# A change to a kernel

A Trainium2 kernel in Tile. Each change is traced through the code before it is run; then its result is given, and at the end why.

## The inputs

From the reference program:

~~~python
D_MODEL = 1024
BATCH = 1
SEQ = 1024
DEPTH = 2
N_META = 16
CHUNK = 64
N_PAD = (-N_META) % CHUNK
DN_HEADS = 4
DN_HEAD_DIM = 128
DN_WIDTH = DN_HEADS * DN_HEAD_DIM
SC_GROUPS = 4
SC_WIDTH = D_MODEL - DN_WIDTH
MIX_WIDTH = DN_WIDTH + SC_WIDTH
DN_CONV = 3
SC_CONV = 3
D_FF = ((-(-8 * D_MODEL // 3) + 255) // 256) * 256
RMS_EPS = 1e-6
L2_EPS = 1e-6
IN_SIZES = (3 * DN_WIDTH, DN_WIDTH, 2 * DN_HEADS, 2 * DN_HEADS, SC_WIDTH, SC_WIDTH, SC_WIDTH)
IN_WIDTH = 4 * DN_WIDTH + 4 * DN_HEADS + 3 * SC_WIDTH
kernel_name = "hymba_gdn_shortconv_encoder"
_drawn_inputs = setup_inputs
def setup_inputs(seed: int = 0) -> dict:
    key = jax.random.key(seed)
    ks = jax.random.split(key, 16)
    f32 = jnp.float32
    x = jax.random.normal(ks[0], (BATCH, SEQ, D_MODEL), f32)
    meta_tokens = jax.random.normal(ks[1], (N_META, D_MODEL), f32)
    norm1_w = 1.0 + 0.01 * jax.random.normal(ks[2], (DEPTH, D_MODEL), f32)
    w_in = jax.random.normal(ks[3], (DEPTH, D_MODEL, IN_WIDTH), f32) * D_MODEL ** -0.5
    conv_qkv_w = jax.random.normal(ks[4], (DEPTH, DN_CONV, 3 * DN_WIDTH), f32) * DN_CONV ** -0.5
    a_log = jnp.log(jax.random.uniform(ks[5], (DEPTH, 2, DN_HEADS), f32, minval=1.0, maxval=16.0))
    dt = jnp.exp(jax.random.uniform(ks[6], (DEPTH, 2, DN_HEADS), f32,
                                    minval=math.log(1e-3), maxval=math.log(1e-1)))
    dt_bias = dt + jnp.log(-jnp.expm1(-dt))
    dn_norm_w = 1.0 + 0.01 * jax.random.normal(ks[7], (DEPTH, DN_HEAD_DIM), f32)
    sc_conv_w = jax.random.normal(ks[8], (DEPTH, SC_CONV, SC_WIDTH), f32) * SC_CONV ** -0.5
    w_out = jax.random.normal(ks[9], (DEPTH, MIX_WIDTH, D_MODEL), f32) * MIX_WIDTH ** -0.5
    norm2_w = 1.0 + 0.01 * jax.random.normal(ks[10], (DEPTH, D_MODEL), f32)
    w_gate_up = jax.random.normal(ks[11], (DEPTH, D_MODEL, 2 * D_FF), f32) * D_MODEL ** -0.5
    w_down = jax.random.normal(ks[12], (DEPTH, D_FF, D_MODEL), f32) * D_FF ** -0.5
    final_norm_w = 1.0 + 0.01 * jax.random.normal(ks[13], (D_MODEL,), f32)
    return {"x": x, "meta_tokens": meta_tokens, "norm1_w": norm1_w, "w_in": w_in,
            "conv_qkv_w": conv_qkv_w, "a_log": a_log, "dt_bias": dt_bias,
            "dn_norm_w": dn_norm_w, "sc_conv_w": sc_conv_w, "w_out": w_out,
            "norm2_w": norm2_w, "w_gate_up": w_gate_up, "w_down": w_down,
            "final_norm_w": final_norm_w}
def setup_inputs(seed=0):
    import zlib
    import numpy as np
    out = dict(_drawn_inputs(seed))
    spreads = {}
    factors = {'meta_tokens': 2.865,
     'norm1_w': 3.116,
     'dn_norm_w': 8.0,
     'norm2_w': 6.153,
     'final_norm_w': 5.486}
    for name, (base, spread) in spreads.items():
        noise = np.random.default_rng([zlib.crc32(name.encode()), seed]).standard_normal(out[name].shape)
        drawn = base * np.exp(spread * noise) if base else spread * noise
        out[name] = __import__('jax').numpy.asarray(drawn.astype(out[name].dtype))
    for name, factor in factors.items():
        out[name] = (out[name] * factor).astype(out[name].dtype)
    return out
~~~

## The kernel

This version passes the check below. Parts that the changes do not touch are left out, as marked.

~~~python
from contextlib import ExitStack
import concourse.bass as bass
import concourse.tile as tile
from concourse import mybir
from concourse._compat import with_exitstack
F32 = mybir.dt.float32
F32R = mybir.dt.float32r
BF16 = mybir.dt.bfloat16
AF = mybir.ActivationFunctionType
ALU = mybir.AluOpType
DEPTH = 2
D = 1024
KT = 8
NMETA = 16
L = 1040
H = 4
HD = 128
FT = 22
# ... lines 19 to 32 left out
def trunk(ctx: ExitStack, tc: tile.TileContext, xT, w_in, w_ba, w_out, w_gu, w_dn,
          par_d, alog_d, dtb_d, cst_d, eye_d, out):
    nc = tc.nc
    sb = ctx.enter_context(tc.tile_pool(name="sb", bufs=1))
# ... lines 37 to 45 left out
    def row(tag, dt=F32, bufs=1):
        return sb.tile([128, L], dt, tag=tag, bufs=bufs, name=nm(tag))
    def t2k(tag):
        return sb.tile([128, 4, 128], F32, tag="ck2", bufs=5, name=nm(tag))
# ... lines 50 to 68 left out
    mm = nc.tensor.matmul
    act = nc.scalar.activation
    tt = nc.vector.tensor_tensor
    stt = nc.vector.scalar_tensor_tensor
    ts = nc.vector.tensor_scalar
    ptt = nc.gpsimd.tensor_tensor
    dma = nc.sync.dma_start
    adma = nc.scalar.dma_start
# ... lines 77 to 79 left out
    ones = sb.tile([128, 128], F32, name="ones")
    nc.vector.memset(ones, 1.0)
    epsc = sb.tile([128, 1], F32, name="epsc")
    act(out=epsc, in_=ones[:, 0:1], func=AF.Copy, scale=EPS)
# ... lines 84 to 118 left out
    def dense(ws, xs, chunks, evac, pool=None, order=None):
        K = len(xs)
        banks = {}
        def part(c, ks):
# ... lines 123 to 130 left out
            for k in ks:
                (wh, wl), (xh, xl) = ws[k], xs[k]
                seen[0] += 1
                mm(ps[:, :n], wh, xh[:, n0:n1], start=(seen[0] == 1), stop=False)
                mm(ps[:, :n], wh, xl[:, n0:n1], start=False, stop=False)
                last_mm[0] = mm(ps[:, :n], wl, xh[:, n0:n1], start=False, stop=(seen[0] == K))
# ... lines 137 to 164 left out
    def split_scaled(h, wcol, xh, xl):
        act(out=xh, in_=h, func=AF.Copy, scale=wcol)
        return stt(out=xl, in0=h, scalar=wcol, in1=xh.bitcast(F32), op0=ALU.mult, op1=ALU.subtract)
    def add_sq(h, ss, first, add=nc.vector.tensor_tensor, dve=False, prev=None):
        if first:
# ... lines 170 to 177 left out
    cols = {}
    def finish_rstd(ss, chunks):
        for j, (n0, n1) in enumerate(chunks):
            n = n1 - n0
            ps = bank("abb"[j])
            mm(ps[:, :n], ones, ss[:, n0:n1], start=True, stop=True)
            act(out=ss[:, n0:n1], in_=ps[:, :n], func=AF.Sqrt, scale=1.0 / D, bias=cols["eps"])
            nc.vector.reciprocal(out=ss[:, n0:n1], in_=ss[:, n0:n1])
    def finish_bc(ss, n0, n1, dst, ps=None, r=None):
        e = (n1 - n0) // 4
        sums = ps is None
        ps = bank("a") if sums else ps
        for j in range(4 if sums else 0):
            mm(ps[32 * j:32 * j + 32, 0:e], ones[:, 0:32], ss[:, n0 + e * j:n0 + e * j + e], start=True, stop=True, skip_group_check=True)
        r = (c4k("r") if r is None else r)[:, 0:e]
        act(out=r, in_=ps[:, 0:e], func=AF.Sqrt, scale=1.0 / D, bias=cols["eps"])
        nc.vector.reciprocal(out=r, in_=r)
# ... lines 195 to 199 left out
    S = [(("a0", "a1", "a2"), "a3"), (("b0", "b1", "b2"), "b3")]
# ... lines 201 to 212 left out
    for _ in range(11):
        mm(pw[:, 0:128], ones, ones, start=True, stop=True)
# ... lines 215 to 218 left out
    for j, (n0, n1) in enumerate(FULL):
# ... lines 220 to 228 left out
        if j == 0:
            hi, lo = (p1t[:, r, 0:1024].rearrange("p (k m) -> p k m", k=8) for r in (1, 2))
            for k0 in (0, 4):
                wsplit(w_in[0, 5, :, k0:k0 + 4, :], hi[:, k0:k0 + 4, :], lo[:, k0:k0 + 4, :], t2k("rw"))
# ... lines 233 to 236 left out
    def first_sums():
        for i in range(4):
# ... lines 239 to 245 left out
            for j in range(4):
                mm(fps[32 * j:32 * j + 32, 0:260], ones[:, 0:32], sqs[i][:, 260 * j:260 * j + 260], start=(i == 0), stop=(i == 3), skip_group_check=True)
        finish_bc(ss, 0, L, dram.tile([4, 260], F32, name=nm("rsd")), fps)
# ... lines 249 to 259 left out
    tt(out=sel2, in0=ident[:, 0:16], in1=ident[:, 32:48], op=ALU.add)
    for j in (2, 3):
        tt(out=sel2, in0=sel2, in1=ident[:, 32 * j:32 * j + 16], op=ALU.add)
    dma(misc, cst_d[:, C_MISC:C_MISC + 1])
    mask16 = misc[:, 0:1]
    cols["eps"] = epsc
# ... lines 266 to 270 left out
    for l in range(DEPTH):
# ... lines 272 to 294 left out
        def conv(src, dst, wc, prev=None, o=0):
            after(act(out=dst[:, o:L], in_=src[:, o:L], func=AF.Copy, scale=pcol(wc + 1)), prev)
# ... lines 297 to 319 left out
        def gate_rows():
            for (n0, n1) in FULL:
                ps = pacc()
                for k in range(KT):
                    j = k % 4
                    mm(ps[32 * j:32 * j + 32, :n1 - n0], wb[:, k, :], hrows[k][:, n0:n1], start=(k < 4), stop=(k > 3), skip_group_check=True)
                act(out=bat[:, n0:n1], in_=ps[:, :n1 - n0], func=AF.Copy)
        def gates():
            tt(out=bat, in0=bat, in1=rstd, op=ALU.mult)
            ps = bank("b")
            for c in range(9):
                s0 = 0 if c == 0 else 16 + 128 * (c - 1)
                mm(ps[:, c * 16:(c + 1) * 16], bat[:, s0:s0 + 128], sel2, start=True, stop=True)
# ... lines 333 to 338 left out
            sv = [scr[:, 144 * i:144 * i + 144] for i in range(4)]
            psv = ps[:, 0:144].rearrange("p (c q e) -> p c q e", c=9, q=2)
            for d in range(2):
                tt(out=sv[0][:, 36 * d:36 * d + 36].rearrange("p (c h) -> p c h", c=9), in0=psv[:, :, 1, 4 * d:4 * d + 4],
                   in1=dtb[:, l, 4 * d:4 * d + 4].unsqueeze(1).to_broadcast([128, 9, 4]), op=ALU.add)
                ts(out=sv[0][:, 72 + 36 * d:108 + 36 * d].rearrange("p (c h) -> p c h", c=9), in0=psv[:, :, 0, 4 * d:4 * d + 4], scalar1=-1.0, scalar2=None, op0=ALU.mult)
            act(out=sv[1], in_=sv[0], func=AF.Abs)
            act(out=sv[1], in_=sv[1], func=AF.Exp, scale=-1.0)
            ts(out=sv[2], in0=sv[1], scalar1=2.0, scalar2=None, op0=ALU.add)
            nc.vector.reciprocal(out=sv[2], in_=sv[2])
            tt(out=sv[1], in0=sv[1], in1=sv[2], op=ALU.mult)
            tt(out=sv[2], in0=sv[1], in1=sv[1], op=ALU.mult)
            ts(out=sv[3], in0=sv[2], scalar1=1.0 / 17.0, scalar2=None, op0=ALU.mult)
            for q in (15, 13, 11, 9, 7, 5, 3):
                stt(out=sv[3], in0=sv[3], scalar=1.0 / q, in1=sv[2], op0=ALU.add, op1=ALU.mult)
            stt(out=sv[3], in0=sv[3], scalar=1.0, in1=sv[1], op0=ALU.add, op1=ALU.mult)
            ts(out=sv[0], in0=sv[0], scalar1=0.0, scalar2=None, op0=ALU.max)
            stt(out=sv[0], in0=sv[3], scalar=2.0, in1=sv[0], op0=ALU.mult, op1=ALU.add)
# ... lines 357 to 359 left out
            for d in range(2):
                tt(out=g[:, d], in0=sv[0][:, 36 * d:36 * d + 36].rearrange("p (c h) -> p c h", c=9),
# ... lines 362 to 364 left out
            for d in range(2):
                mm(psG[:, 36 * d:36 * d + 36], (utri, ltri)[d], fl(g)[:, 36 * d:36 * d + 36], start=True, stop=True)
            mm(psG[:, 72:144], ones, fl(g), start=True, stop=True)
# ... lines 368 to 374 left out
            tt(out=fl(nGb), in0=fl(negG), in1=sv[0][:, 72:144], op=ALU.subtract)
# ... lines 376 to 386 left out
        def normalise(dst, l2, r):
            r4 = row(Y[1] + "f")[:, 0:260]
            act(out=r4, in_=l2[:, 0:260], func=AF.Sqrt, scale=1.0, bias=epsc)
            nc.vector.reciprocal(out=r4, in_=r4)
# ... lines 391 to 396 left out
        def k_out(c, prev):
# ... lines 398 to 403 left out
            kt = t2k("kt")
            act(out=kt[0:n].rearrange("p a b -> p (a b)"), in_=ps[0:n], func=AF.Copy)
            adma(vkd[c, 0:n, 1, :], kt[0:n].rearrange("p a b -> p (a b)"))
# ... lines 407 to 427 left out
        def chunk_g(c):
# ... lines 429 to 437 left out
            adma(gr[0:n, 0:nd, :, 0:n], gd[c, 0:nd, :, 0:n].partition_broadcast(n))
# ... lines 439 to 441 left out
            act(out=gr[0:n, 0:nd, :, 0:n], in_=gr[0:n, 0:nd, :, 0:n], func=AF.Exp, scale=-1.0)
            if c > 0:
                adma(dtd[c].rearrange("d p x -> p d x"), gr.rearrange("p d h i -> p d (h i)"))
            elif not last:
                for d in ds:
                    adma(dtd[c, d].rearrange("p (h i) -> p h i", h=4)[0:n, :, 0:n], gr[0:n, d, :, 0:n])
        def chunk_p(c):
            n, s0 = span(c)
            kk = bank("b").rearrange("p (h i) -> p h i", h=4)
            for h in range(H):
                end = mm(kk[:, h, 0:n], KTt[:, h, s0:s0 + 128], KTt[:, h, s0:s0 + n], start=True, stop=True)
                if h == 0:
                    after(end, last_mm[0])
            k_out(c, end)
            for d in (dirs0 if c == 0 else (0, 1)):
                gr = ptm[c % 4][:, d]
                P0 = t2k("p0")[0:16, :, 0:16] if c == 0 else None
                dst = P0 if c == 0 else Pv[d][:, 4 * c - 4:4 * c, :]
                tt(out=dst, in0=kk[0:n, :, 0:n], in1=gr[0:n, :, 0:n], op=ALU.mult)
                if c == 0:
                    dma(m0d[d, 0].rearrange("h j i -> j h i"), P0)
                    def meta(d=d):
                        mt = t2k("mt").rearrange("p a b -> p (a b)")[0:4].rearrange("p (w a b) -> p w a b", w=2, a=16)
                        Wm, Zm = mt[:, 0], mt[:, 1]
                        Tm = t2k("mt").rearrange("p a b -> p (a b)")[0:4, 0:256].rearrange("p (a b) -> p a b", a=16)
                        dma(Wm, m0d[d, 0])
                        dma(Zm, eye_d[0:4, :, :][:, 0:16, 0:16])
                        for s in (range(15, 0, -1) if d == 0 else range(0, 15)):
                            r0, r1, a0, a1 = (0, s, s, 16) if d == 0 else (s + 1, 16, 0, s + 1)
                            sh = [4, r1 - r0, a1 - a0]
                            ptt(out=Tm[:, r0:r1, a0:a1], in0=Wm[:, r0:r1, s:s + 1].to_broadcast(sh), in1=Zm[:, s:s + 1, a0:a1].to_broadcast(sh), op=ALU.mult)
                            ptt(out=Zm[:, r0:r1, a0:a1], in0=Zm[:, r0:r1, a0:a1], in1=Tm[:, r0:r1, a0:a1], op=ALU.subtract)
# ... lines 474 to 478 left out
        def chunk_a0():
            qk = bank("b")
            low(lambda: [mm(qk[32 * h:32 * h + 32, 0:16], KTt[:, h, 0:32], QT[:, h, 0:16], start=True, stop=True, skip_group_check=True) for h in range(H)])
            for d in range(2):
                dt_ = t2k("dt")[:, 0, 0:16]
# ... lines 484 to 486 left out
        def chunk_a(c):
# ... lines 488 to 491 left out
            low(lambda: [mm(qk[0:n, h, 0:n], KTt[:, h, s0:s0 + n], QT[:, h, s0:s0 + n], start=True, stop=True) for h in range(H)])
            for d in (0, 1):
                dt_ = t2k("dt")
# ... lines 495 to 522 left out
        def invert():
# ... lines 524 to 526 left out
            def turn_back(d):
                rows, cols = (Xi[:, d], Xi[:, d].rearrange("p i c -> p c i"))[::1 - 2 * d]
                after(nc.vector.transpose(out=XB[d].rearrange("p q c -> p c q"), in_=cols), evacs[-1])
# ... lines 530 to 544 left out
            kw = dict(start=True, stop=True, skip_group_check=True)
# ... lines 546 to 548 left out
            def first(part):
# ... lines 550 to 552 left out
                def turn(q):
                    out = []
                    for i in range(2):
                        out += [mm(pss[i][B[s ^ 2 * i], q, :], Pv[d][B[f], 16 * i + q, B[s]], XB[d][B[f], 16 * i + q, :], **kw) for (d, f, s) in pairs]
                    return out
                low(lambda: [turn(q) for q in range(8 * part, 8 * part + 8)][0][0], True)
                if part == 1:
                    act(out=QS[:, halves[0], :], in_=pss[0], func=AF.Copy, scale=-1.0)
                    act(out=QS[H64[0], halves[1], :], in_=pss[1][H64[1]], func=AF.Copy, scale=-1.0)
                    act(out=QS[H64[1], halves[1], :], in_=pss[1][H64[0]], func=AF.Copy, scale=-1.0)
            def second_third(qs, part):
# ... lines 564 to 566 left out
                def turn(q):
                    out = [mm(ps2[B[f], q - qs.start, :], QS[B[s], q, :], Pv[d][B[s], q, B[s]], **kw) for (d, f, s) in pairs]
                    return out + [mm(ps3[B[s], q - qs.start, :], Pv[d][B[s], q, B[s]], QS[B[s], q, :], **kw) for (d, f, s) in (pairs[0], pairs[2])]
# ... lines 570 to 581 left out
            def fourth():
                pss = [view(bank("fb"[i % 2]), 64) for i in range(4)]
                def turns(i):
                    out = []
                    for q in range(8):
                        for j in (i, i + 1):
                            for d in range(2):
                                F_, S_ = H64[d], H64[1 - d]
                                out.append(mm(pss[j][S_ if j == i else F_, q, :], Pv[d][F_, 8 * j + q, S_], XF[F_, 8 * j + q, :], **kw))
                    return out
                low(lambda: [turns(i) for i in (0, 2)][0][0], True)
                for j in range(4):
                    if j % 2 == 0:
                        act(out=XS[:, eights[j], :], in_=pss[j], func=AF.Copy, scale=-1.0)
                    else:
                        act(out=XS[H64[0], eights[j], :], in_=pss[j][H64[1]], func=AF.Copy, scale=-1.0)
                        ts(out=XS[H64[1], eights[j], :], in0=pss[j][H64[0]], scalar1=-1.0, scalar2=None, op0=ALU.mult)
            def fifth():
                pss = [view(bank("fb"[i % 2]), 64) for i in range(4)]
                def turns(i):
                    out = []
                    for q in range(8):
                        for j in (i, i + 1):
                            for d in range(2):
                                F_, S_ = H64[d], H64[1 - d]
                                out.append(mm(pss[j][F_ if j == i else S_, q, :], XS[S_, 8 * j + q, :], Pv[d][S_, 8 * j + q, S_], **kw))
# ... lines 608 to 617 left out
            return ([lambda: turn_back(0), lambda: (turn_back(1), fill()), None] + [lambda i=i: first(i) for i in range(2)] + [None] + [lambda qs=qs, i=i: second_third(qs, i) for qs in halves for i in range(2)]
                    + [None, fourth, None, fifth])
        l2s = {}
        def sums(which, q, sq_):
            if which not in l2s:
                l2s[which] = bank("f")
            for j, (n0, n1) in enumerate([(260 * j, 260 * j + 260) for j in range(4)]):
                one = mm(l2s[which][32 * j:32 * j + 32, :n1 - n0], sel[:, 3 - q:35 - q], sq_[:, n0:n1], start=(q == 0), stop=(q == 3), skip_group_check=True)
# ... lines 626 to 631 left out
        def query_lengths(l2):
            r4 = t2k("r4").rearrange("p a b -> p (a b)")[:, 0:260]
# ... lines 634 to 636 left out
            rows = t2k("rows").rearrange("p a b -> p (a b)")[:, 0:128]
# ... lines 638 to 714 left out
        def v_store(i, v, c0):
            ps = pa()
            if c0 == 0:
                low(lambda: nc.tensor.transpose(ps[:, 0:128], v[:, 0:128], ident))
                vm = t2k("vm")[0:32, 0, :]
# ... lines 720 to 725 left out
            else:
# ... lines 727 to 730 left out
                adma(vkd[c0:c0 + 4, :, 0, i * 128:(i + 1) * 128].rearrange("c p e -> p c e"), vt.rearrange("p (c e) -> p c e", c=4))
# ... lines 732 to 776 left out
        St = [t2k("S") for _ in range(2)]
        qso = [t2k("qs") for _ in range(2)]
# ... lines 779 to 787 left out
        def scan_step(d, c, first, final, tied=False, behind=None):
# ... lines 789 to 801 left out
            def gm(*args, **kw):
                one = mm(*args, **kw)
# ... lines 804 to 812 left out
            if first:
# ... lines 814 to 823 left out
            if not first:
# ... lines 825 to 827 left out
                for h in range(H):
                    act(out=qs[0:n, h, :], in_=b1[0:n, h, :], func=AF.Copy, scale=negE[0:n, d, c, h:h + 1])
# ... lines 830 to 834 left out
            for h in range(H):
                if not final:
                    ready[d]["C"] = act(out=vs[0:n, h, :], in_=vr[0:n, h, :], func=AF.Copy, scale=bkd[0:n, d, c, h:h + 1])
# ... lines 838 to 845 left out
            for h in range(H):
                gm(po[0:n, h, :], As[h], vn[0:n, h, :], start=True, stop=True, skip_group_check=True)
            if not final:
                for h in range(H):
                    if first:
# ... lines 851 to 854 left out
            if c not in done:
                done.add(c)
                if first:
# ... lines 858 to 863 left out
        def meta_step(d, tied=False, behind=None):
# ... lines 865 to 873 left out
            def heads(ps, lhs, rhs, ph=None, start=True, stop=True):
                for h in range(H):
                    one = mm(ps[P[h], 0:128], lhs(h), rhs(h), start=start, stop=stop, skip_group_check=True)
# ... lines 877 to 881 left out
            if d == 0:
# ... lines 883 to 887 left out
                for h in range(H):
                    ready[d]["C"] = act(out=bd[P[h], 128 * h:128 * h + 128], in_=b1[P[h], 0:128], func=AF.Copy, scale=m0[P[h], 0:1])
# ... lines 890 to 892 left out
                one = mm(b0, K, bd, start=True, stop=True)
# ... lines 894 to 901 left out
            act(out=qs, in_=b1[:, 0:128], func=AF.Copy, scale=m0[:, 1:2])
# ... lines 903 to 917 left out
            act(out=st, in_=st, func=AF.Sqrt)
            nc.vector.reciprocal(out=st, in_=st)
# ... lines 920 to 922 left out
        def finalize(c, n, s0, pof, qs, sz):
# ... lines 924 to 935 left out
            act(out=st[0:n], in_=st[0:n], func=AF.Sqrt)
            nc.vector.reciprocal(out=st[0:n], in_=st[0:n])
# ... lines 938 to 973 left out
        for j, (n0, n1) in enumerate(chunks):
# ... lines 975 to 997 left out
        for (n0, n1) in hcut[0] + hcut[1]:
# ... lines 999 to 1009 left out
        def out_part(z, m):
            dense(wload(w_out[l, m, :, 0:4, :], 4), os_, hcut[z], add_h(m), pwide)
            v, sv = half(hr[m][:, o0:L], z), half(ss[:, o0:L], z)
            if m == 0:
                act(out=sv, in_=v, func=AF.Square)
            else:
                sq = c4k("sq")[:, 0:NB].rearrange("p (g e) -> p g e", g=2)
                act(out=sq, in_=v, func=AF.Square)
                tt(out=sv, in0=sv, in1=sq, op=ALU.add)
# ... lines 1019 to 1060 left out
        def prod(ps, w, t, j, first, stop=True, prev=None):
            nk = w[0].shape[1]
            for k in range(nk):
                cs = slice(CW * j, CW * j + CW)
                th, tl = (t[0][k], t[1][k]) if isinstance(t[0], list) else (t[0][:, k, :], t[1][:, k, :])
                one = mm(ps[:, :CW], w[0][:, k, :], th[:, cs], start=first and k == 0, stop=False, skip_group_check=True)
                if prev is not None and k == 0:
                    after(one, prev)
                mm(ps[:, :CW], w[0][:, k, :], tl[:, cs], start=False, stop=False, skip_group_check=True)
                one = mm(ps[:, :CW], w[1][:, k, :], th[:, cs], start=False, stop=stop and k == nk - 1, skip_group_check=True)
            return one
        def raw4(tag):
            if tag == "raw":
                return wp.tile([128, WK, 128], F32, tag="raw", bufs=2, name=nm("raw"))
            return t2k("rw")
# ... lines 1076 to 1111 left out
        for m in range(KT + 2):
# ... lines 1113 to 1125 left out
            if k < 4:
                if k == 0:
                    T["T1"] = t_tile(Y[0][2])
                act(out=hx(k, 1), in_=hx(k, 1), func=AF.Copy, scale=pcol(P_N2 + k))
# ... lines 1130 to 1153 left out
        finish_bc(ss, o0, L, rsd[0], r=early[2][1][:, o0:L])
# ... lines 1155 to 1161 left out
        at, read_out = [0], {}
# ... lines 1163 to 1339 left out
        for f in range(FT):
# ... lines 1341 to 1373 left out
            end = f == FT - 1
            for n, a in ([("S3", A21), ("A22", A22), ("S4", s4), ("A12", A12)] if end else
# ... lines 1376 to 1393 left out
            def p3(j):
                prod(ps["c", j], W["S4"], T["B22"], j, False)
                (gadd if end else gset)(ps["c", j], j)
            def p6(j):
# ... lines 1398 to 1401 left out
                (gset if end else gadd)(ps["b", j], j)
            def block():
                P = [pbank(), ps["c", 1] if NJ == 2 else pbank(), ps["c", 0]]
                A, (B, C, D) = kw, bw
                def bp(b, w, k, t, first=False):
                    wh, wl = (v[:, k:k + 2, :] for v in w)
                    for i in range(2):
                        mm(P[b][:, :E], wh[:, i, :], t[0][:, i, :], start=first and i == 0, stop=False, skip_group_check=True)
                        mm(P[b][:, :E], wh[:, i, :], t[1][:, i, :], start=False, stop=False, skip_group_check=True)
                        mm(P[b][:, :E], wl[:, i, :], t[0][:, i, :], start=False, stop=i == 1, skip_group_check=True)
# ... lines 1412 to 1437 left out
                bp(1, D, 0, TB[3])
# ... lines 1439 to 1456 left out
            if end:
# ... lines 1458 to 1483 left out
                block_operands(False)
                block_operands(True)
        hb = [big(X[0][0]), big(X[0][1])]
        hr = [hb[m // 4][:, m % 4, :] for m in range(KT)]
        dw["B"] = flat(Y[0][1])
        ax = big(X[0][2], F32R)
        rest = []
        def plain_load(f):
            dw["u", f] = b_room(2)
            dma(dw["u", f], ad[f][:, o0:L])
            held["u", f], held["v", f] = (NB * ((nr[1] - i) % 7) for i in (1, 2))
        def plain_row(f):
            u = dw.pop(("u", f))
            del held["u", f], held["v", f]
            lo = row(X[1], F32R, 3) if f < 3 else row(X[1] + "f", F32R)
            act(out=ax[:, f, o0:L], in_=u, func=AF.Copy)
            behind(tt(out=lo[:, o0:L], in0=u, in1=ax[:, f, o0:L].bitcast(F32), op=ALU.subtract))
            rest.append((ax[:, f, :], lo))
        wds = []
        fin_w = []
        def last_weights(m):
            if not fin_w:
                fin_w.append(flat(Y[0][2], F32R)[:, 0:4096].rearrange("p (m k e) -> p m k e", m=8, k=4))
                rows = [row(Y[1], F32R, 3) for _ in range(3)] + [row(Y[1] + "f", F32R)]
                fin_w.append([r[:, 512 * q:512 * q + 512].rearrange("p (k e) -> p k e", k=4) for r in rows for q in range(2)])
            hi, lo = fin_w[0][:, m], fin_w[1][m]
            wsplit(w_dn[l, m, :, 0:NF, :], hi, lo, raw4(("raw", "ck2")[m % 2]))
            wds.append([(hi[:, k], lo[:, k]) for k in range(4)])
        TO = {"P2": (0, 0, ALU.add), "P1": (0, 0, ALU.add), "P5": (1, 1, ALU.add), "P3": (0, 1, ALU.add),
              "P6": (0, 1, ALU.add), "P7": (1, 1, ALU.add), "P4": (1, 0, ALU.add)}
        FIRST = {"P2": (0, 0), "P5": (1, 1), "P3": (0, 1), "P7": (1, 0)}
        bks, begun = {}, {}
        for i in range(NF):
            u = (42, 44, 46, 70)[i]
            under[u - 3].append(lambda i=i: plain_load(i))
            under[u].append(lambda i=i: plain_row(i))
        for u, (p, b, m) in enumerate(UNITS):
            if b == 1 and p in FIRST:
                dh, z = FIRST[p]
                q = 4 * dh + m
                after(dma(half(hr[q][:, o0:L], z), half(hd[q][:, o0:L], z)), begun[u - 2])
            at[0] = u
            for fn in under[u]:
                fn()
            if last and u == 77:
                for q in range(KT):
                    last_weights(q)
            if not last and u >= len(UNITS) - 2:
                pre["dn", u - len(UNITS) + 2] = wload(w_dn[l, u - len(UNITS) + 2, :, 0:NF, :], NF)
            if p in ("P5", "P2", "P1") and b == 0:
                for j in range(NJ):
                    bks[p == "P2", m, j] = pbank()
            wh, wl = dw.pop(("w", u))
            for j in range(NJ):
                ps = bks[p == "P2", m, j]
                cs = slice(CW * j, CW * j + CW)
                for k in range(3):
                    th, tl = t_slot(3 * (u // 4) + k)
                    st = p in ("P2", "P5", "P1") and b == 0 and k == 0
                    en = b == NBK - 1 and k == 2
                    one = mm(ps[:, :CW], wh[:, k, :], th[:, cs], start=st, stop=False, skip_group_check=True)
                    begun.setdefault(u, one)
                    mm(ps[:, :CW], wh[:, k, :], tl[:, cs], start=False, stop=False, skip_group_check=True)
                    mm(ps[:, :CW], wl[:, k, :], th[:, cs], start=False, stop=en, skip_group_check=True)
                if b == NBK - 1:
                    dh, z, op = TO[p]
                    h = part(hr[4 * dh + m], z, j)
                    read_out[u] = tt(out=h, in0=pin(ps), in1=h, op=op)
        if not last:
            x = new_x(Y)
        ss = row("rstd")
        if not last:
            for m in range(KT):
                then = next_norm(m, x[m], par[:, (l + 1) * P_L + P_N1 + m:(l + 1) * P_L + P_N1 + m + 1], ss)
                dense(pre.pop(("dn", m)) if m < 2 else wload(w_dn[l, m, :, 0:NF, :], NF), rest, chunks, add_h(m, then), pwide)
                dma(hd[m], hr[m])
        else:
            def last_scale(n0, n1, ps, e):
                r = c4k("r")[:, 0:e]
                act(out=r, in_=ps[:, 0:e], func=AF.Sqrt, scale=1.0 / D, bias=cols["eps"])
# ... lines 1564 to 1570 stand in the diff
                h = hr[q][:, n0:n1]
# ... lines 1572 to 1581 stand in the diff
                ps = bank("a")
                def summed(v, first, end):
                    for j in range(4):
                        mm(ps[32 * j:32 * j + 32, 0:e], ones[:, 0:32], v[:, e * j:e * j + e], start=first, stop=end, skip_group_check=True)
                for m in range(KT):
                    h = hr[m][:, n0:n1]
                    dense(wds[m], rest, [(n0, n1)], add_h(m), pwide)
                    if m < KT - 1:
                        add_sq(h, sv, m == 0)
                    else:
                        summed(sv, True, False)
                        sq = c4k("sq")[:, 0:n1 - n0]
                        act(out=sq, in_=h, func=AF.Square)
                        summed(sq, False, True)
                    act(out=h, in_=h, func=AF.Copy, scale=par[:, 2 * P_L + m:2 * P_L + m + 1])
                    if pend:
                        pend.pop(0)()
                pb = last_scale(n0, n1, ps, e)
                if n1 < L:
                    pend = [lambda q=q, n0=n0, n1=n1, mul=tt if n0 == 16 and q > 5 else ptt: scaled(q, n0, n1, mul, ss[:, n0:n1], dma) for q in range(KT)]
            for q in range(KT):
                mul, by = (ptt, sv) if q in (3, 6) else (tt, pb)
                scaled(q, n0, n1, mul, by, (dma, adma)[q % 2])
        if not last:
            finish_bc(ss, 0, L, rsd[1])
        hsrc = hd
_NAMES = ["xT", "w_in", "w_ba", "w_out", "w_gu", "w_dn", "par", "alog", "dtb", "cst", "eye"]
def layout(**inp):
    import numpy as np
    f = lambda n: np.asarray(inp[n], dtype=None)
    a = {}
    h = np.concatenate([f("meta_tokens"), f("x")[0]], axis=0)
    a["xT"] = np.ascontiguousarray(h.T).reshape(8, 128, L)
    def tiles(w, kt):
        d, k, m = w.shape
        return np.ascontiguousarray(w.reshape(d, kt, 128, m // 128, 128).transpose(0, 3, 2, 1, 4))
    wi = f("w_in")
    order = [wi[:, :, 0:2048]]
    for i in range(4):
        for base in (2576, 3088, 2064):
            order.append(wi[:, :, base + 128 * i:base + 128 * i + 128])
    a["w_in"] = tiles(np.concatenate(order, axis=2), 8)
    a["w_ba"] = np.ascontiguousarray(wi[:, :, 2048:2064].reshape(DEPTH, 8, 128, 16).transpose(0, 2, 1, 3))
    a["w_out"] = tiles(f("w_out"), 8)
    gu = tiles(f("w_gate_up"), 8)
    a["w_gu"] = np.ascontiguousarray(gu.reshape(DEPTH, 2, FT, 128, 8, 128).transpose(0, 2, 1, 3, 4, 5))
    a["w_dn"] = tiles(f("w_down"), FT)
    par = np.zeros((128, P_W), np.float32)
    for l in range(DEPTH):
        o = l * P_L
        par[:, o + P_N1:o + P_N1 + 8] = f("norm1_w")[l].reshape(8, 128).T
        par[:, o + P_N2:o + P_N2 + 8] = f("norm2_w")[l].reshape(8, 128).T
        par[:, o + P_CV:o + P_CV + 36] = f("conv_qkv_w")[l].reshape(3, 12, 128).transpose(2, 1, 0).reshape(128, 36)
        par[:, o + P_SC:o + P_SC + 12] = f("sc_conv_w")[l].reshape(3, 4, 128).transpose(2, 1, 0).reshape(128, 12)
        par[:, o + P_DN] = f("dn_norm_w")[l]
    par[:, 2 * P_L:2 * P_L + 8] = f("final_norm_w").reshape(8, 128).T
    a["par"] = par
    a["alog"] = np.ascontiguousarray(f("a_log").reshape(DEPTH, 8))
    a["dtb"] = np.ascontiguousarray(f("dt_bias").reshape(DEPTH, 8))
    cst = np.zeros((128, C_W), np.float32)
    i = np.arange(128)
    cst[:, C_ID:C_ID + 128] = np.eye(128)
    cst[:, C_UT:C_UT + 128] = i[:, None] <= i[None, :]
    cst[:, C_LT:C_LT + 128] = i[:, None] >= i[None, :]
    cst[:, C_NF:C_NF + 128] = np.where(i[:, None] > i[None, :], BIG, 0.0)
    cst[:, C_NB:C_NB + 128] = np.where(i[:, None] < i[None, :], BIG, 0.0)
    cst[:, C_SEL:C_SEL + 16] = np.eye(4).reshape(1, 16)
    cst[0:16, C_SEL2:C_SEL2 + 16] = np.eye(16)
    cst[16:32, C_SEL2:C_SEL2 + 16] = np.eye(16)
    cst[0:16, C_MISC] = 1.0
    a["cst"] = cst
    a["eye"] = np.ascontiguousarray(np.broadcast_to(np.eye(32, dtype=np.float32), (128, 32, 32)))
    return a
def kernel(**inputs):
    import numpy as np
    import concourse.bacc as bacc
    from concourse.bass_utils import run_bass_kernel_spmd
    nc = bacc.Bacc("TRN2", target_bir_lowering=False, num_devices=1)
    arrays, args = {}, []
    lay = layout(**inputs)
    for name in _NAMES:
        arrays[f"in_{name}"] = lay[name]
        args.append(nc.dram_tensor(f"in_{name}", lay[name].shape, mybir.dt.from_np(lay[name].dtype), kind="ExternalInput").ap())
    args.append(nc.dram_tensor("out_0", (8, 128, 1024), F32, kind="ExternalOutput").ap())
    with tile.TileContext(nc, schedule_with_timeline_sim=True) as tc:
        trunk(tc, *args)
    r = run_bass_kernel_spmd(nc, [arrays], core_ids=[0])
    o = np.asarray(r.results[0]["out_0"]).reshape(1024, 1024)
    return np.ascontiguousarray(o.T).reshape(1, 1024, 1024)
~~~

## The check

Each version is built for the chip and then run in the instruction-level simulator with its race detector on. The run must end, and the outputs must be finite and agree with the reference within bounds. A version can fail by a data race, a semaphore race, a deadlock, NaN or inf, wrong values, a read of memory that it has not written, or a refusal by the build. The simulator fills memory that was never written with NaN and refuses most reads of bytes that still belong to an earlier tile. Tile gives a tile its slot at its first write; tiles of one tag take their slots in the order in which the code first writes them, while other ready work may be reordered; a deadlock over slots is found when the kernel is built. The race detector takes semaphore waits and drains, with what follows from them, as order. Queue order serves between TensorE's matmuls and transposes, except in the row-tile case below; on another engine it does not order a compute instruction's write after an earlier compute instruction's read, whatever the distance. It also counts as data races, when nothing orders them, two engines on one PSUM bank and 32-partition quadrant, reads included; two matmuls from different row tiles of one tiling mode into one bank and quadrant; and two Pool instructions in which different Q7 cores both read or both write the same 16 partitions, the cores being counted from each operand's start partition. A wait on an engine's compute instruction covers its earlier compute instructions. Most reads of SBUF or PSUM bytes last written under another tensor's name are refused, padding included.

## Change 1, to the kernel above

~~~diff
--- before.py
+++ after.py
@@ -1564,7 +1564,7 @@
                 nc.vector.reciprocal(out=r, in_=r)
                 pb = bank("b")
                 for j in range(4):
-                    mm(pb[:, e * j:e * j + e], pick[:, j, :], r, start=True, stop=True)
+                    mm(pb[:, e * j:e * j + e], pick[32 * j:32 * j + 32, :], r[32 * j:32 * j + 32], start=True, stop=True, skip_group_check=True)
                 act(out=ss[:, n0:n1], in_=pb[:, 0:n1 - n0], func=AF.Copy)
                 return pb[:, 0:n1 - n0]
             def scaled(q, n0, n1, mul, by, store):
@@ -1572,10 +1572,10 @@
                 mul(out=h, in0=h, in1=by, op=ALU.mult)
                 store(out[q, :, n0 - 16:n1 - 16], h)
             pend = []
-            pick = t2k("pick")
+            pick = t2k("pick")[:, 0, :]
             nc.gpsimd.memset(pick, 0.0)
             for j in range(4):
-                nc.gpsimd.memset(pick[32 * j:32 * j + 1, j, :], 1.0)
+                nc.gpsimd.memset(pick[32 * j:32 * j + 1, :], 1.0)
             for (n0, n1) in FIN:
                 e = (n1 - n0) // 4
                 sv = ss[:, n0:n1]
~~~

### Trace

1. The hunks, in order.
- Hunk 1, in `last_scale`: the broadcast matmul goes from `pick[:, j, :]` against all of `r` (K=128) to `pick[32*j:32*j+32, :]` against `r[32*j:32*j+32]` (K=32), with `skip_group_check=True`. The output stays `pb[:, e*j:e*j+e]` in `pb = bank("b")`, on 128 partitions.
- Hunk 2: `pick` becomes the `[128,128]` view `t2k("pick")[:, 0, :]` of a tag `ck2` tile, and the zeroing memset covers that view.
- Hunk 3: the memsets of 1.0 write `pick[32*j:32*j+1, :]`, partitions 0, 32, 64, 96, all in slice 0.

2. Is every byte of `pick` that is read written first? `nc.gpsimd.memset(pick, 0.0)` writes 128 partitions × 128 fp32 columns, which is 512 B per partition. The matmuls read partitions 0-31, 32-63, 64-95, 96-127 of the same columns. Slices 1 to 3 of the tile stay unwritten and no printed line reads them. The tile is still 2 KiB of tag `ck2` with `bufs=5`, first written at the same place, so slot order and space are unchanged.

3. The Pool memsets. The 1.0 writes start at partitions 0, 32, 64, 96 and overlap the zeroed bytes. Counted from each operand's start partition, core 0 writes partition 32, where core 2 wrote in the zeroing memset. That pair is a write after write on overlapping bytes of one tile, which Tile tracks and orders with a wait. The four 1.0 writes lie in four different 16-partition groups and share no bytes, so they do not conflict with each other.

4. Do the values agree? `summed` writes `ps[32*j:32*j+32, 0:e]` from `ones[:, 0:32]`, so quadrant j holds the sums for token quarter j on all 32 partitions. `r` is written on all 128 partitions by `act(out=r, in_=ps[:, 0:e], ...)` and `nc.vector.reciprocal(out=r, in_=r)`. New product: out[m, n] = sum over k of `pick[32j+k, m]` · `r[32j+k, n]` = `r[32j, n]`, since only row 32j of the slice is 1.0. The old product gave the same `r[32j, n]`. The arithmetic is right.

5. Written-bits. Each trip has `start=True, stop=True` on disjoint columns. The Trainium skill, "PSUM — Partial Sum Buffer", states that the first-matmul flag clears the bits over the bank and quadrants and leaves the data alone. Trip 1 therefore clears trip 0's bits but keeps its columns, and nothing accumulates afterwards. `act(out=ss[:, n0:n1], in_=pb[:, 0:n1-n0])` reads 4e columns, all written.

6. Are the operands legal? `lhsT` and `rhs` both start at partition 32j, and the output starts at partition 0 with M=128. The Trainium skill, "TensorE: Matmul & The Clock Gate", says the row of the tile position comes from the start partition of `lhsT`/`rhs`, at 0/32/64/96, and that K=32 slices at distinct row groups run concurrently. The positions are (0,0), (32,0), (64,0), (96,0), all in the allowed set. `FIN` is left out, so e is unknown; the output columns are unchanged by the diff. No refusal follows from the printed lines.

7. Do the four matmuls meet in one bank? By trip:
- j=0: row tile 0, bank `pb`, columns 0:e, quadrants 0-3.
- j=1: row tile 32, bank `pb`, columns e:2e, quadrants 0-3.
- j=2: row tile 64, columns 2e:3e, same bank and quadrants.
- j=3: row tile 96, columns 3e:4e, same bank and quadrants.
All four have the shape K=32, M=128, so they share one tiling mode. `pb` comes from a single `bank("b")` call outside the loop. Before the change all four used the full 128 rows, one row tile, for which queue order serves.

8. What orders them now? Trip 0 waits for the `reciprocal` on `r`, the memsets on `pick` and the slot of `pb`. Trips 1 to 3 read other partitions of the same finished `r` and `pick` and write disjoint columns, so no data dependency links one trip to the next. The loop is printed whole in the diff: it holds only the `mm`, with no `after(...)`, drain or instruction of another engine between trips. Tile gives two TensorE instructions queue order only, and the check excludes queue order across row tiles. The PSUM page cited in step 5 reports that two TensorE writes from different row tiles into one bank and quadrant collide, and that software must synchronise them. Disjoint columns do not help, because the unit is bank × quadrant. Trips 0 and 1 already form such a pair.

9. The readers. The ScalarE copy into `ss` and the later `tt` with `by = pb` are unchanged and wait on the matmuls through Tile. They add no fault.

10. Weighing. Initialisation, values, slots and Pool order close in steps 2 to 5. A build refusal has no support in step 6. The fault of steps 7 and 8 holds on every schedule, at the first `last_scale` call in the last layer. The forecast is that the build succeeds and the race detector reports a PSUM bank conflict between the row-tiled matmuls into `pb`.

Verdict before the run: it fails with a data race (chance of passing: 6 in 100).

### Result

The version failed with a data race.

~~~text
PsumBankConflict: PSUM bank conflict (core 0): PE WRITE(pb_2583_24572) and the earlier PE WRITE(pb_2583_24572) both use PSUM bank 2, partitions 0-31, and nothing orders them: the earlier instruction is PE instruction #15446 and engine PE is only synchronized with PE instructions through #15430. PSUM collision: two Tensor Engine matmuls from different row tiles (stationary operands at SBUF partitions 0 and 32, tiling mode 32x128) write the same PSUM bank quadrant (partitions 0-127 and 0-127) without ordering. The PE array runs different row tiles of one tiling mode concurrently; on trn2 this is NRT error 1004 (PSUM_COLLISION) at 4 or more fp32 columns per matmul and silently wrong sums at 1-2 columns.
Prior Instruction I-24573 :  PE Matmult wait:S[Pool_49]>=98 out=[dt.float32@pb_2583_24572_set:[[512, 128], [1, 128]]] in=[dt.float32@r_2582_24569_set:[[1040, 32], [1, 128]], dt.float32@pick_2565_24413_set:[[512, 32], [1, 128]]] start_tensor_calc=True stop_tensor_calc=True tile_size=(32, 128) tile_position=(0, 0)  update:S[PE_49]++1
Current Instruction I-24574 :  PE Matmult wait:S[Pool_49]>=99 out=[dt.float32@pb_2583_24572_set+128:[[512, 128], [1, 128]]] in=[dt.float32@r_2582_24569_set+33280:[[1040, 32], [1, 128]], dt.float32@pick_2565_24413_set+16384:[[512, 32], [1, 128]]] start_tensor_calc=True stop_tensor_calc=True tile_size=(32, 128) tile_position=(32, 0)  update:S[PE_49]++1
~~~

## Trying a fix

Steps 7 and 8 found it: I-24573 at tile_position (0, 0) and I-24574 at (32, 0) write `pb`, bank 2, with PE synchronized only through #15430. A repair needs a semaphore order between trips; copying each quarter out inside the loop supplies it without extra banks.

~~~diff
--- before.py
+++ after.py
@@ -1566,5 +1566,5 @@
                 for j in range(4):
                     mm(pb[:, e * j:e * j + e], pick[32 * j:32 * j + 32, :], r[32 * j:32 * j + 32], start=True, stop=True, skip_group_check=True)
-                act(out=ss[:, n0:n1], in_=pb[:, 0:n1 - n0], func=AF.Copy)
+                    act(out=ss[:, n0 + e * j:n0 + e * j + e], in_=pb[:, e * j:e * j + e], func=AF.Copy)
                 return pb[:, 0:n1 - n0]
             def scaled(q, n0, n1, mul, by, store):
~~~

Each ScalarE copy waits for its matmul, and the next matmul waits for that copy, since Tile serializes two engines on one bank of a tensor even at disjoint columns. Thus every row tile is ordered after the previous one. The copies still cover `ss[:, n0:n1]`, the message showing e = 128. Slots and space are unchanged. The risk is that Tile tracks columns instead of banks, which the notes make unlikely. Chance of passing: 91 in 100.

The patched version passed the check.

The run confirms the build, the slots, the race checks and the values of the patched version, which was not run on a chip. It is a cure: each of the first three copies reads the bank between two row tiles, so the next matmul waits. The message shows e = 128 for one call only; that the copies cover `ss[:, n0:n1]` in every call rests on the left-out `FIN`, and the pass agrees with it. It gives up any overlap of the four matmuls. "A repair needs a semaphore order between trips" is too strong: a separate bank for each row tile would also do.

## Why change 1 failed

The Trainium skill, "PSUM — Partial Sum Buffer", gives the rule: two TensorE writes from different row tiles of one tiling mode collide in one bank and quadrant when nothing orders them, disjoint columns or not. Before the change `pick[:, j, :]` against all of `r` made one row tile, where queue order serves. A chip would be harmed: message and page both give error 1004 at 4 or more fp32 columns (not run on a chip).

The trace in hindsight. Steps 7 and 8 decided it, and the message names trips 0 and 1. Two details are false, and neither touches the verdict: step 1 counts three hunks where the diff has two, and step 8 has trip 0 wait for all the memsets and trips 1 to 3 read a finished `pick`, while I-24573 waits for Pool count 98 and I-24574 for 99. That second wait orders nothing between the matmuls. Step 6 left e open because `FIN` is left out; the message settles e = 128 for this call and shows that the build accepted the sliced operands. Step 7 rested on the left-out `bank`, shown as PSUM bank 2. The first run ended before the comparison. The patched version keeps the one-slice `pick`, its memsets and the K=32 matmuls, and it passed: the Pool order of step 3 and the values of step 4 hold there.

To carry over. When a change slices `lhsT` and `rhs` to 32- or 64-partition blocks at different start partitions, list each matmul's output bank and quadrants: different row tiles of one tiling mode into one bank and quadrant need separate PSUM tiles, or a wait or an explicit drain between them, even on disjoint columns.
